# A change to a kernel

A Trainium2 kernel in Tile. Each change is traced through the code before it is run; then its result is given, and at the end why.

## The inputs

From the reference program:

~~~python
D_MODEL = 1024
BATCH = 1
SEQ = 2048
DEPTH = 1
DEC_BATCH = 8
DEC_SEQ = 8
PAST_LEN = 16384
PAGE_SIZE = 128
MIX_WIDTH = D_MODEL
SGU_WIDTH = MIX_WIDTH // 2
SGU_GROUPS = 8
SGU_GROUP_DIM = SGU_WIDTH // SGU_GROUPS
SGU_CHUNK = 128
RET_WIDTH = MIX_WIDTH - SGU_WIDTH
RET_HEADS = 4
RET_DK = RET_WIDTH // RET_HEADS
RET_DV = RET_WIDTH // RET_HEADS
RET_CHUNK = 128
ROPE_THETA = 10000.0
PLE_DIM = 256
RMS_EPS = 1e-6
LN_EPS = 1e-5
IN_WIDTH = 3 * SGU_WIDTH + RET_HEADS * (2 * RET_DK + 2 * RET_DV)
kernel_name = "hybrid_sgu_retention_decode_step"
_drawn_inputs = setup_inputs
def setup_inputs(seed: int = 0) -> dict:
    key = jax.random.key(seed)
    ks = jax.random.split(key, 16)
    f32 = jnp.float32
    nrm = lambda k, shape, s: jax.random.normal(k, shape, f32) * s
    return {
        "x_prompt": nrm(ks[0], (BATCH, SEQ, D_MODEL), 1.0),
        "x_sample": nrm(ks[1], (DEC_BATCH, DEC_SEQ, D_MODEL), 1.0),
        "state_ret": nrm(ks[2], (DEPTH, DEC_BATCH, RET_HEADS, RET_DK, RET_DV), 0.5),
        "p_prompt": nrm(ks[3], (DEPTH, BATCH, SEQ, PLE_DIM), 1.0),
        "p_sample": nrm(ks[4], (DEPTH, DEC_BATCH, DEC_SEQ, PLE_DIM), 1.0),
        "w_in": nrm(ks[5], (DEPTH, D_MODEL, IN_WIDTH), D_MODEL ** -0.5),
        "w_out": nrm(ks[6], (DEPTH, MIX_WIDTH, D_MODEL), MIX_WIDTH ** -0.5),
        "norm_pre": 1.0 + nrm(ks[7], (DEPTH, D_MODEL), 0.05),
        "norm_post": 1.0 + nrm(ks[8], (DEPTH, D_MODEL), 0.05),
        "sgu_w": nrm(ks[9], (DEPTH, SGU_GROUPS, SGU_CHUNK, SGU_CHUNK), SGU_CHUNK ** -0.5),
        "sgu_b": 1.0 + nrm(ks[10], (DEPTH, SGU_GROUPS, SGU_CHUNK), 0.1),
        "sgu_ln": 1.0 + nrm(ks[11], (DEPTH, SGU_WIDTH), 0.05),
        "ret_gn": 1.0 + nrm(ks[12], (DEPTH, RET_HEADS * RET_DV), 0.05),
        "w_ple_proj": nrm(ks[13], (DEPTH, PLE_DIM, D_MODEL), PLE_DIM ** -0.5),
        "w_ple_gate": nrm(ks[14], (DEPTH, D_MODEL, D_MODEL), D_MODEL ** -0.5),
    }
def setup_inputs(seed=0):
    import zlib
    import numpy as np
    out = dict(_drawn_inputs(seed))
    spreads = {}
    factors = {}
    for name, (base, spread) in spreads.items():
        noise = np.random.default_rng([zlib.crc32(name.encode()), seed]).standard_normal(out[name].shape)
        drawn = base * np.exp(spread * noise) if base else spread * noise
        out[name] = __import__('jax').numpy.asarray(drawn.astype(out[name].dtype))
    for name, factor in factors.items():
        out[name] = (out[name] * factor).astype(out[name].dtype)
    return out
~~~

## The kernel

This version passes the check below. Parts that the changes do not touch are left out, as marked.

~~~python
import heapq
import math
from contextlib import ExitStack
import numpy as np
import concourse.bacc as bacc
import concourse.bass as bass
import concourse.tile as tile
from concourse import bass_utils, mybir
from concourse._compat import with_exitstack
F32 = mybir.dt.float32
F32R = mybir.dt.float32r
BF16 = mybir.dt.bfloat16
AF = mybir.ActivationFunctionType
ALU = mybir.AluOpType
ENG = mybir.EngineType
P = 128
D = 1024
KD = 8
NT = 16
TS = 64
SB = 8
SL = 8
PAST = 16384
HEADS = 4
DK = 128
G = 8
RMS_EPS = 1e-6
LN_EPS = 1e-5
GELU_C = math.sqrt(2.0 / math.pi)
GELU_A = 0.044715
SAMPLE = NT
GAMMA = [1.0 - 2.0 ** (-5.0 - h) for h in range(HEADS)]
PH_T = 104
PH_S = 114
PH_U = 74
PH_O = 138
LAG_L = 14
LAG_O = 30
LAG_D = 12
LAG_W = 14
WARM = 36
F_A = 7
F_B = 20
F_0 = 10
F_U = 22
SLOTS = 101
class Stream:
    def __init__(self):
        self.count = 0
        self.live = []
        self.seq = 0
        self.events = []
    def at(self, count, fn):
        self.seq += 1
        heapq.heappush(self.events, (count, self.seq, fn))
    def later(self, lag, fn):
        self.at(self.count + lag, fn)
    def start(self, gen, lag=0):
        self.seq += 1
        item = [self.count + lag, self.seq, gen]
        self.live.append(item)
        return item
    def _step(self, item):
        try:
            lag = next(item[2])
            item[0] = self.count + (lag or 0)
        except StopIteration:
            self.live.remove(item)
    def _due(self):
        while self.events and self.events[0][0] <= self.count:
            heapq.heappop(self.events)[2]()
    def tick(self):
        self.count += 1
        self._due()
        for item in sorted((i for i in self.live if i[0] <= self.count), key=lambda i: (i[0], i[1])):
            self.pe = False
            self._step(item)
            if self.pe:
                break
    def finish(self, item):
        while item in self.live:
            self._step(item)
    def drain(self):
        while self.live or self.events:
            self.tick()
@with_exitstack
def hybrid_step(ctx: ExitStack, tc: tile.TileContext, a: dict):
    nc = tc.nc
    V, S, GP, PE, SY = nc.vector, nc.scalar, nc.gpsimd, nc.tensor, nc.sync
    const = ctx.enter_context(tc.tile_pool(name="const", bufs=1))
    ring = ctx.enter_context(tc.tile_pool(name="ring", bufs=SLOTS))
    work = ctx.enter_context(tc.tile_pool(name="work", bufs=2))
    ps_main = ctx.enter_context(tc.tile_pool(name="ps_main", bufs=4, space=bass.MemoryType.PSUM))
    ps_side = ctx.enter_context(tc.tile_pool(name="ps_side", bufs=4, space=bass.MemoryType.PSUM))
    dram = ctx.enter_context(tc.tile_pool(name="dram", bufs=1, space=bass.MemoryType.DRAM))
    uid = [0]
    def name(s):
        uid[0] += 1
        return f"{s}_{uid[0]}"
    def slot(label, shape, dt=F32):
        return ring.tile(shape, dt, tag="slot", name=name(label))
    def wtile(shape, dt=F32):
        return slot("W", shape, dt)
    def xhalves(shape, dt=F32, label="X"):
        return [slot(label, shape, dt) for _ in range(2)]
    def t2k(shape, dt=F32):
        return slot("t2", shape, dt)
    def t1k(shape, dt=F32):
        return slot("t1", shape, dt)
    def block_rows(n):
        return work.tile([P, D], F32, tag="bt", name=name("bt"), bufs=2)[0:n]
    def tiny(w):
        return work.tile([P, w], F32, tag="tiny", name=name("ti"), bufs=16)
    def zbank():
        return ps_main.tile([P, 512], F32, tag="z", name=name("z"))
    def sbank():
        return ps_side.tile([P, 512], F32, tag="s", name=name("s"))
    f = lambda ap: ap.bitcast(F32)
    specs = dict(npre=[P, KD], mask=[P, HEADS, P], tril=[P, P], cols=[P, 16], sbias=[P, G], retgn=[P, 4], sbias_s=[TS, G], mask_s=[TS, TS], maskb=[P, SB])
    cst = {k: const.tile(s, F32, name="c_" + k) for k, s in specs.items()}
    npre, mask, tril, cols, sbias, retgn, sbias_s, mask_s, maskb = (cst[k] for k in specs)
    wk = {False: cols[:, 0:4], True: cols[0:TS, 4:8]}
    epsd = {False: cols[:, 8:12], True: cols[0:TS, 12:16]}
    rsall = const.tile([P, NT + 1, 6], F32, name="rsall")
    factors = const.tile([P, 3], F32, name="factors")
    for i, v in enumerate((0.5, math.sqrt(GELU_A), GELU_C)):
        GP.memset(factors[:, i : i + 1], v)
    nhalf = const.tile([P, 2], F32, name="nhalf")
    GP.memset(nhalf, -0.5)
    zero = const.tile([P, P], BF16, name="zero")
    GP.memset(zero, 0.0)
    warm = const.tile([P, 1], F32, name="warm")
    S.activation(out=warm, in_=nhalf[:, 0:1], func=AF.Tanh)
    mixT = [dram.tile([4 if t < NT else 2, P, KD, 32], F32, name=f"mixT{t}") for t in range(NT + 1)]
    x2T = [dram.tile([4 if t < NT else 2, P, KD, 32], F32, name=f"x2T{t}") for t in range(NT + 1)]
    xsum = [
        {k: [dram.tile([P, 4, P], F32, name=f"x{k}{j}{i}") for i in "hl"] for k in ("S1", "S2", "S3", "S4")} for j in range(NT // 2)
    ]
    x2d = [dram.tile([P if t < NT else TS, D], F32, name=f"x2d{t}") for t in range(NT + 1)]
    st = Stream()
    np_ = lambda t: TS if t == SAMPLE else P
    def store(dst, src, q=None):
        st.later(LAG_D, lambda: (q or SY).dma_start(out=dst, in_=src))
    def blocks(tile_, src, n):
        parts = src if isinstance(src, list) else [src]
        out = tile_.rearrange("p (b k r) -> p b k r", b=4, r=32)
        by_k, k = out.rearrange("p b k r -> p k b r"), 0
        for part in parts:
            nk = part.shape[1] // P
            V.transpose(out=by_k[:, k : k + nk], in_=part.rearrange("p (k b r) -> p k b r", b=4, r=32))
            k += nk
        return out
    def scatter(dst, src, n, qu=None):
        def go(q):
            (qu or SY).dma_start(
                out=dst[q].rearrange("(b c) k r -> c b k r", b=4), in_=src[32 * q : 32 * q + 32]
            )
        for q in range(n // 32):
            st.later(LAG_D + 3 * q, lambda q=q: go(q))
    def mm(out, l, r, start, stop, again=False):
        st.pe = True
        PE.matmul(out, lhsT=l, rhs=r, start=start, stop=stop, skip_group_check=again)
    def weight_pass(specs):
        table, steps = {}, []
        for spec in specs:
            cell = []
            def load(spec=spec, cell=cell):
                raw = wtile([P, 512])
                SY.dma_start(out=raw, in_=spec[2])
                cell.append(raw)
            def high(spec=spec, cell=cell):
                raw, sc = cell[0], spec[3]
                hi = wtile([P, 512], F32R)
                if sc is None:
                    S.copy(out=hi, in_=raw)
                else:
                    S.activation(out=hi, in_=raw, func=AF.Copy, scale=sc)
                cell.append(hi)
            def low(spec=spec, cell=cell):
                (raw, hi), sc = cell, spec[3]
                lo = wtile([P, 512], F32R)
                if sc is None:
                    V.tensor_tensor(out=lo, in0=raw, in1=f(hi), op=ALU.subtract)
                else:
                    V.scalar_tensor_tensor(out=lo, in0=raw, scalar=sc, in1=f(hi), op0=ALU.mult, op1=ALU.subtract)
                table[spec[0], spec[1]] = (hi, lo)
                cell.clear()
            steps.append((load, high, low))
        return table, steps
    def fill(steps, counts):
        for (load, high, low), c in zip(steps, counts):
            st.at(c - LAG_W, load)
            st.at(c, high)
            st.at(c + 3, low)
    def in_specs(groups):
        return [(g, k, a["w_in"][g, k], npre[:, k : k + 1]) for g in groups for k in range(KD)]
# ... lines 197 to 212 left out
    def load_xT(t):
        src = a["xsT"] if t == SAMPLE else a["xT"][t]
        raw = xhalves([P, 4, np_(t)])
        for h in range(2):
            SY.dma_start(out=raw[h], in_=src[:, 4 * h : 4 * h + 4, :])
        return raw
    def load_tok(t):
        src = a["xs"] if t == SAMPLE else a["x"][t]
        raw = xhalves([P, 512])
        for h in range(2):
            SY.dma_start(out=raw[h][0 : np_(t)], in_=src[:, 512 * h : 512 * h + 512])
        return raw
    def main_mms(t, ops, table, g, ks, bank):
# ... lines 226 to 228 left out
        for i, k in enumerate(ks):
            first, last = i == 0, i == n - 1
            if t == SAMPLE:
                out.append(lambda k=k, first=first: mm(bank[0], op(0, k), table[g, k][0], first, False))
                out.append(lambda k=k, last=last: mm(bank[0], op(0, k), table[g, k][1], False, last))
            else:
                out.append(lambda k=k, first=first: mm(bank[0], op(0, k), table[g, k][0], first, False))
                out.append(lambda k=k: mm(bank[0], op(0, k), table[g, k][1], False, False))
                out.append(lambda k=k, last=last: mm(bank[0], op(1, k), table[g, k][0], False, last))
        return out
    def result_of(t, bank):
        yield 1
        if t != SAMPLE:
            return bank
        c = t2k([TS, 512])
        S.copy(out=c, in_=bank[TS:P, :])
        yield 3
        V.tensor_tensor(out=c, in0=bank[0:TS, :], in1=c, op=ALU.add)
        yield 3
        return c
    def rms_scale(out, ssq, n, scale):
        GP.tensor_scalar(out=out, in0=ssq, scalar1=scale, scalar2=RMS_EPS, op0=ALU.mult, op1=ALU.add)
        GP.tensor_tensor(out=out, in0=out, in1=nhalf[0:n, 0:1], op=ALU.pow)
    sgu = {}
    def sgu_weights():
        raw = xhalves([P, 4, P])
        for h in range(2):
            SY.dma_start(out=raw[h], in_=a["sguT"][:, 4 * h : 4 * h + 4, :])
        yield 20
        his, los = xhalves([P, 4, P], F32R), xhalves([P, 4, P], F32R)
        for h in range(2):
            V.tensor_tensor(out=raw[h], in0=raw[h], in1=tril.unsqueeze(1).broadcast_to([P, 4, P]), op=ALU.mult)
            yield 3
            S.copy(out=his[h], in_=raw[h])
            yield 3
            V.tensor_tensor(out=los[h], in0=raw[h], in1=f(his[h]), op=ALU.subtract)
        sgu["w"] = (his, los)
    def sgu_norm():
        lnw = work.tile([P, 512], F32, tag="lc", name="lnw", bufs=1)
        SY.dma_start(out=lnw, in_=a["sgu_ln"])
        sgu["ln"] = lnw
    def sgu_weights_sample():
        raw = t2k([TS, G, TS])
        SY.dma_start(out=raw, in_=a["sguT_s"])
        yield 16
        V.tensor_tensor(out=raw, in0=raw, in1=mask_s.unsqueeze(1).broadcast_to([TS, G, TS]), op=ALU.mult)
        sgu["ws"] = raw
    def gelu(src, t):
        n = np_(t)
        g = t2k([P, 512])[0:n]
        S.activation(out=g, in_=src, func=AF.Square, scale=rsall[0:n, t, 4:5])
        yield 4
        V.scalar_tensor_tensor(out=g, in0=g, scalar=1.0, in1=src, op0=ALU.add, op1=ALU.mult)
        yield 4
        S.activation(out=g, in_=g, func=AF.Tanh, scale=rsall[0:n, t, 5:6])
        yield 4
        V.scalar_tensor_tensor(out=g, in0=g, scalar=1.0, in1=src, op0=ALU.add, op1=ALU.mult)
        return g
    sbatch = {}
    su_ = {}
    def s_post(t, part, bank):
        n = np_(t)
        src = yield from result_of(t, bank)
        rsh, s2 = rsall[0:n, t, 3:4], rsall[0:n, t, 2:3]
        b = t // 4
        if part == 0:
# ... lines 295 to 300 left out
            fc = tiny(1)[0:n]
            GP.tensor_tensor(out=fc, in0=mv[:, 1:2], in1=rsall[0:n, t, 1:2], op=ALU.add)
            GP.tensor_tensor(out=fc, in0=fc, in1=nhalf[0:n, 0:1], op=ALU.pow)
            yield 6
            V.tensor_scalar(out=w, in0=w, scalar1=mv[:, 0:1], scalar2=fc, op0=ALU.subtract, op1=ALU.mult)
            yield 2
            GP.tensor_tensor(out=w, in0=w, in1=sgu["ln"][0:n], op=ALU.mult)
            yield 7
            if t == SAMPLE:
                store(a["o_sguv"], w)
                sbatch["v", b] = w
            else:
# ... lines 313 to 317 left out
                for q in range(4):
# ... lines 319 to 321 left out
                    yield 1
                    GP.tensor_tensor(out=los[q][:, :, t % 4, :], in0=i, in1=f(o), op=ALU.subtract)
        elif part == 1:
            su_[t] = yield from gelu(src, t)
        else:
            th = t2k([P, 512])[0:n]
            S.activation(out=th, in_=src, func=AF.Tanh, scale=rsh)
            yield 4
            V.scalar_tensor_tensor(out=th, in0=th, scalar=1.0, in1=src, op0=ALU.add, op1=ALU.mult)
# ... lines 331 to 373 left out
        for h in range(2):
            yield 2
            for i in range(2):
                bt = blocks(t2k([P, 512]), [us[h][c][:, i, :] for c in range(2)], P)
                scatter(mixT[4 * b + 2 * h + i][:, :, 0:4, :], bt, P)
                yield 3
    def sgu_sample(uu):
        v = sbatch.pop(("v", SAMPLE // 4))
        ps = sbank()
        for g in range(G):
            c = slice(64 * g, 64 * g + 64)
            mm(ps[0:TS, c], sgu["ws"][:, g, :], v[:, c], True, True)
            yield 0
        yield 1
        for g in range(G):
            c = slice(64 * g, 64 * g + 64)
            V.scalar_tensor_tensor(
                out=uu[:, c], in0=ps[0:TS, c], scalar=sbias_s[:, g : g + 1], in1=uu[:, c], op0=ALU.add, op1=ALU.mult
            )
        scatter(mixT[SAMPLE][:, :, 0:4, :], blocks(t2k([TS, 512]), uu, TS), TS)
    def rms_of_x(t, tok):
        n = np_(t)
        acc2 = tiny(2)[0:n]
        for h in range(2):
            S.activation(out=tok[h][0:n], in_=tok[h][0:n], func=AF.Square, accum_out=acc2[:, h : h + 1])
        yield 6
        r = rsall[0:n, t, 0:1]
        acc = tiny(1)[0:n]
        GP.tensor_tensor(out=acc, in0=acc2[:, 0:1], in1=acc2[:, 1:2], op=ALU.add)
        GP.tensor_scalar(out=acc, in0=acc, scalar1=1.0 / D, scalar2=RMS_EPS, op0=ALU.mult, op1=ALU.add)
        GP.tensor_tensor(out=r, in0=acc, in1=nhalf[0:n, 0:1], op=ALU.pow)
        GP.tensor_tensor(out=rsall[0:n, t, 3:6], in0=factors[0:n], in1=r.broadcast_to([n, 3]), op=ALU.mult)
        GP.tensor_scalar(out=rsall[0:n, t, 1:2], in0=acc, scalar1=4.0 * LN_EPS, scalar2=None, op0=ALU.mult)
        GP.tensor_tensor(out=rsall[0:n, t, 2:3], in0=rsall[0:n, t, 3:4], in1=rsall[0:n, t, 3:4], op=ALU.mult)
    ret = {}
    def r_qk(t, pr, bank, done=False):
        base = st.count - 24
        n = np_(t)
        smp = t == SAMPLE
        src = (bank if done else (yield from result_of(t, bank)))[0:n]
        rs = rsall[0:n, t, 0:1]
        cs = ret.pop(("cs", t))
        v8 = src.rearrange("p (x c) -> p x c", c=64)
        t1, t2 = t2k([P, 4, 2, 64])[0:n], t2k([P, 4, 2, 64])[0:n]
        cosb = cs[0:n, 0:64].unsqueeze(1).broadcast_to([n, 8, 64])
        sinb = cs[0:n, 64:128].unsqueeze(1).broadcast_to([n, 8, 64])
        V.scalar_tensor_tensor(out=t1.rearrange("p x y c -> p (x y) c"), in0=v8, scalar=rs, in1=cosb, op0=ALU.mult, op1=ALU.mult)
        V.scalar_tensor_tensor(out=t2.rearrange("p x y c -> p (x y) c"), in0=v8, scalar=rs, in1=sinb, op0=ALU.mult, op1=ALU.mult)
        yield 6
        qk = t2k([P, 4, 2, 64])[0:n]
        GP.tensor_tensor(out=qk[:, :, 0, :], in0=t1[:, :, 0, :], in1=t2[:, :, 1, :], op=ALU.subtract)
        GP.tensor_tensor(out=qk[:, :, 1, :], in0=t1[:, :, 1, :], in1=t2[:, :, 0, :], op=ALU.add)
        qk = qk.rearrange("p x y c -> p x (y c)")
        w = wk[smp][:, 2 * pr : 2 * pr + 2].unsqueeze(2).broadcast_to([n, 2, P])
        GP.tensor_tensor(out=qk[:, 2:4, :], in0=qk[:, 2:4, :], in1=w, op=ALU.mult)
        ret["k", t] = qk
        ret["at", t] = st.count
        yield 10
        bt = blocks(t2k([P, 512])[0:n], qk.rearrange("p x c -> p (x c)"), n)
        qkT = dram.tile([n // 32, P, 4, 32], F32, tag=f"qkT{n}", name=name("qkT"), bufs=4)
        scatter(qkT, bt, n)
        yield max(0, base + PH_T - LAG_L - st.count)
        raw = t2k([P, n // 32, 4, 32])
        SY.dma_start(out=raw, in_=qkT.rearrange("a p k r -> p a k r"))
        yield LAG_L
        T = t2k([P, 4, n])
        S.copy(out=T.rearrange("p k (a r) -> p a k r", r=32), in_=raw)
        ret["T", t] = (T, st.count + 3)
    def r_vg(t, pr, bank, done=False):
        n = np_(t)
        base = st.count - 48
        src = (bank if done else (yield from result_of(t, bank)))[0:n]
        rs, rsh = rsall[0:n, t, 0:1], rsall[0:n, t, 3:4]
        v = t1k([P, 2, P])[0:n]
        S.activation(out=v.rearrange("p h e -> p (h e)"), in_=src[:, 0:256], func=AF.Copy, scale=rs)
        g = t1k([P, 256])[0:n]
        S.activation(out=g, in_=src[:, 256:512], func=AF.Tanh, scale=rsh)
        yield 4
        V.scalar_tensor_tensor(out=g, in0=g, scalar=1.0, in1=src[:, 256:512], op0=ALU.add, op1=ALU.mult)
        yield max(0, base + PH_U - st.count)
        while ("k", t) not in ret or st.count < ret["at", t] + F_U:
            yield 2
        yield from (r_sample if t == SAMPLE else r_tile)(t, pr, v, g)
    def r_scores(t, msk):
        n = np_(t)
        while ("T", t) not in ret or st.count < ret["T", t][1]:
            yield 2
        T = ret["T", t][0]
        ret["scored"] = st.count
        ps = sbank()[0:n, 0 : 2 * n].rearrange("p (h c) -> p h c", h=2)
        for h in range(2):
            mm(ps[:, h, :], T[:, 2 + h, :], T[:, h, :], True, True)
            yield 0
        yield 1
        s = t1k([P, 2, n])[0:n]
        V.tensor_tensor(out=s, in0=ps, in1=msk, op=ALU.mult)
        ret["S", t] = s
    def r_norm(t, pr, ps, g):
        n = np_(t)
        smp = t == SAMPLE
        yield 1
        stt = tiny(12).rearrange("p (h s) -> p h s", h=2)[0:n]
        mv = tiny(4).rearrange("p (h s) -> p h s", h=2)[0:n]
        for h in range(2):
            V.bn_stats(out=stt[:, h, :], in_=ps[:, h, :])
        for h in range(2):
            V.bn_aggr(out=mv[:, h, :], in_=stt[:, h, :])
        yield 3
        hs = slice(2 * pr, 2 * pr + 2)
        fc = tiny(2)[0:n]
        GP.tensor_tensor(out=fc, in0=mv[:, :, 1], in1=epsd[smp][:, hs], op=ALU.add)
        GP.tensor_tensor(out=fc, in0=fc, in1=nhalf[0:n], op=ALU.pow)
        GP.tensor_scalar(out=fc, in0=fc, scalar1=rsall[0:n, t, 3:4], scalar2=None, op0=ALU.mult)
        yield 6
        o = t1k([P, 2, P])[0:n]
# ... lines 489 to 493 left out
        yield 3
        GP.tensor_tensor(out=o, in0=o, in1=g.rearrange("p (h e) -> p h e", h=2), op=ALU.mult)
        yield 4
        bt = blocks(t1k([P, 256])[0:n], o.rearrange("p h e -> p (h e)"), n)
        scatter(mixT[t][:, :, 4 + 2 * pr : 6 + 2 * pr, :], bt, n)
    def r_tile(t, pr, v, g):
        while ret.get(("turn", pr), 0) != t:
            yield 2
        base = st.count - PH_U
        qk = ret.pop(("k", t))
        pu = sbank()[:, 0:256].rearrange("p (h e) -> p h e", h=2)
        for h in range(2):
            mm(pu[:, h, :], qk[:, 2 + h, :], v[:, h, :], True, True)
            yield 0
        yield 1
# ... lines 509 to 513 left out
        else:
            for h in range(2):
# ... lines 516 to 518 left out
                )
        if t == NT - 1:
            yield 2
            for h in range(2):
                S.mul(out=new[:, h, :], in_=new[:, h, :], mul=GAMMA[2 * pr + h] ** -P)
            store(a["o_stp"][:, 2 * pr : 2 * pr + 2, :], new)
        else:
            ret["st"] = new
        yield max(0, base + PH_S - st.count)
        yield from r_scores(t, mask[:, 2 * pr : 2 * pr + 2, :])
        T = ret.pop(("T", t))[0]
        yield max(0, max(base + PH_O, ret["scored"] + 22) - st.count)
        s = ret.pop(("S", t))
        po = sbank()[:, 0:256].rearrange("p (h e) -> p h e", h=2)
# ... lines 533 to 539 left out
    def r_sample_state(pr):
        ret["maskq"] = wtile([P, SB, TS])
        SY.dma_start(out=ret["maskq"], in_=a["maskq"])
        for h in range(2):
            sts, split = [], []
            for q in range(2):
                s = wtile([P, 4, P])
                SY.dma_start(out=s, in_=a["state"][2 * pr + h, q])
                yield 20
                S.mul(out=s, in_=s, mul=GAMMA[2 * pr + h] ** SL)
                sts.append(s)
                for j in range(2):
                    c = wtile([P, 2, 2, P], F32R)
                    i = s[:, 2 * j : 2 * j + 2, :]
                    S.copy(out=c[:, :, 0, :], in_=i)
                    yield 3
                    V.tensor_tensor(out=c[:, :, 1, :], in0=i, in1=f(c[:, :, 0, :]), op=ALU.subtract)
                    split.append(c)
            yield 4
            ret["sst", h] = (sts, split)
    def masked_queries(qs):
        out = []
        for q in range(2):
            z = wtile([P, 4, 2, TS], F32R)
            for i in range(2):
                GP.tensor_tensor(
                    out=z[:, :, i, :],
                    in0=f(qs[:, i, :]).unsqueeze(1).broadcast_to([P, 4, TS]),
                    in1=ret["maskq"][:, 4 * q : 4 * q + 4, :],
                    op=ALU.mult,
# ... lines 570 to 573 left out
    def r_sample(t, pr, v, g):
        yield max(0, ret["sample", pr] - st.count)
        yield from r_scores(t, mask_s.unsqueeze(1).broadcast_to([TS, 2, TS]))
        T, qk = ret.pop(("T", t))[0], ret.pop(("k", t))
        zs = []
        for h in range(2):
# ... lines 580 to 598 left out
        S.copy(out=o, in_=po[TS:P])
# ... lines 600 to 603 left out
        kc, vc = wtile([P, 2, P], F32R), wtile([P, 4, P], F32R)
        k = qk[:, 2:4, :]
        S.copy(out=kc[0:TS], in_=k)
        S.copy(out=vc[0:TS, 0:2, :], in_=v)
        S.copy(out=vc[TS:P, 0:2, :], in_=v)
# ... lines 609 to 612 left out
        def by_batch(n, i, q):
            z = wtile([P, 4, P], F32R)[0:n]
            GP.tensor_tensor(
                out=z,
                in0=f(vc[0:n, i, :]).unsqueeze(1).broadcast_to([n, 4, P]),
                in1=maskb[0:n, 4 * q : 4 * q + 4].unsqueeze(2).broadcast_to([n, 4, P]),
                op=ALU.mult,
            )
            return z.rearrange("p b e -> p (b e)")
# ... lines 622 to 640 left out
    PRODUCTS = {
# ... lines 642 to 644 left out
    ORDER = ("m1", "m5", "u2", "c12", "u3", "c21", "c11")
    RETENTION = ("m1", "m5", "c11", "u2", "c12", "c21", "u3")
    def fast_weights(src, scale=None):
        table, raws, jobs = {}, {}, []
        def load(r, c, k):
            raw = slot("wraw", [P, 512])
            SY.dma_start(out=raw, in_=src(c, 4 * r + k))
            raws[r, c, k] = raw
        def scaled(r, c, k):
            sc = scale and scale(4 * r + k)
            if sc is not None:
                S.mul(out=raws[r, c, k], in_=raws[r, c, k], mul=sc)
        def job(key, k, raw, needs=(), total=None):
            cell = []
            def high():
                hi = slot("W", [P, 512], F32R)
                S.copy(out=hi, in_=raw())
                cell.append(hi)
            def low():
                lo = slot("W", [P, 512], F32R)
                V.tensor_tensor(out=lo, in0=raw(), in1=f(cell[0]), op=ALU.subtract)
                table[key, k] = (cell[0], lo)
                cell.clear()
            jobs.append(([lambda n=n: load(*n) for n in needs], [lambda n=n: scaled(*n) for n in needs], total, high, low))
        def combine(dst, x, y, op):
            V.tensor_tensor(out=raws[dst], in0=raws[x], in1=raws[y], op=op)
# ... lines 671 to 689 left out
    def fast_fill(jobs, counts):
        for (loads, scales, total, high, low), c in zip(jobs, counts):
            for fn in loads:
                st.at(c - 8 - LAG_W, fn)
            for fn in scales:
                st.at(c - 9, fn)
            if total:
                st.at(c - 7, total)
            st.at(c, high)
            st.at(c + 4, low)
    class Fast:
        first = False
        order = ORDER
        def __init__(self, tiles, tab, source, post, begin, aside, more):
            self.tiles, self.tab, self.source, self.post_, self.begin_ = tiles, tab, source, post, begin
            self.aside, self.more = aside, more
            self.sample = tiles[0] == SAMPLE
            self.raw, self.ops = {}, {}
            self.length = (32 if self.sample else 84) + sum(len(c) for c in aside)
        def load(self):
            for i, h in ((0, 0), (0, 1)) if self.sample else ((0, 0), (1, 0), (1, 1), (0, 1)):
                t = self.tiles[i]
                raw = slot("X", [P, np_(t) // 32, 4, 32])
                SY.dma_start(out=raw, in_=self.source[t].rearrange("a p k r -> p a k r")[:, :, 4 * h : 4 * h + 4, :])
                self.raw[i, h] = raw
        def split(self, key, raw):
            if self.sample:
                cat = slot("A", [P, 4, P], F32R)
                hi, lo, ops = cat[:, :, 0:TS], cat[:, :, TS:P], (cat,)
            else:
                hi, lo = ops = slot("A", [P, 4, P], F32R), slot("A", [P, 4, P], F32R)
            if raw.shape[1] != 4 or len(raw.shape) == 4:
                hi, lo = (o.rearrange("p k (a r) -> p a k r", r=32) for o in (hi, lo))
            S.copy(out=hi, in_=raw)
            yield 4
            V.tensor_tensor(out=lo, in0=raw, in1=f(hi), op=ALU.subtract)
            self.ops[key] = ops
        def total(self, x, y, op):
            out = slot("sum", [P, 4, 4, 32])
            V.tensor_tensor(out=out, in0=x, in1=y, op=op)
            return out
# ... lines 731 to 755 left out
        def begin(self):
            if self.begin_:
                self.begin_(self.tiles)
        def need(self, key):
            while key not in self.ops:
                assert self.prepping in st.live
                st._step(self.prepping)
        def main(self):
            return self.main_sample() if self.sample else self.main_pair()
# ... lines 765 to 772 left out
                        def go(x=x, y=y, b=b, k=k, j=j, new=new):
                            self.need(x)
                            start, stop = k == 0 and j == 0, k == 3 and j == 2
                            if start and new:
                                banks[b] = zbank() if b in "ac" else sbank()
                            hi, lo = self.ops[x]
                            wh, wl = self.tab[y, k]
                            mm(banks[b], (hi, hi, lo)[j][:, k, :], (wh, wl, wh)[j], start and new, stop, not new)
# ... lines 781 to 785 left out
        def after(self, p, banks):
            t0, t1 = self.tiles
            c = self.parts = getattr(self, "parts", {})
            yield 1
            def copy(key, b):
                c[key] = slot("C", [P, 512])
                S.copy(out=c[key], in_=banks[b])
            def add(key, b, t, part):
                V.tensor_tensor(out=c[key], in0=banks[b], in1=c[key], op=ALU.add)
                st.start(self.post_(t, part, c[key]), 1)
# ... lines 796 to 836 left out
                        def go(i=i, x=x, y=y, b=b, k=k, j=j):
                            self.need(x)
                            first, last = i < 2 and k == 0 and j == 0, k == 3 and j == 1
                            if first:
                                banks[b] = zbank()
                            mm(banks[b], self.ops[x][0][:, k, :], self.tab[y, k][j], first, last, i >= 2)
# ... lines 843 to 847 left out
    def spill_sums(j):
# ... lines 849 to 857 left out
        ]
        for key, raw, total in todo:
            total()
            yield 8
# ... lines 862 to 865 left out
            yield 10
            for o, d in zip((hi, lo), xsum[j][key]):
                store(d, f(o))
            yield 14
    class FastR(Fast):
        def __init__(self, tiles, tab, pr, order):
            self.pr, self.order = pr, order
            Fast.__init__(self, tiles, tab, None, self.finished, None, [], None)
        def finished(self, t, part, src):
            return (r_vg, r_qk)[part](t, self.pr, src, True)
        def load(self):
            for t in self.tiles:
                cs = work.tile([P, P], F32, tag="cs", name=name("cs"), bufs=5)
                SY.dma_start(out=cs[0 : np_(t)], in_=a["cs"][t, 0 : np_(t)])
                ret["cs", t] = cs
        def prep(self):
# ... lines 882 to 891 left out
            def fetch(x):
                if x in half:
                    i, h = half[x]
                    raws[x] = slot("X", [P, 4, P])
                    SY.dma_start(out=raws[x], in_=a["xT"][self.tiles[i]][:, 4 * h : 4 * h + 4, :])
                else:
                    ops = slot("A", [P, 4, P], F32R), slot("A", [P, 4, P], F32R)
                    for o, d in zip(ops, xsum[self.tiles[0] // 2][x]):
                        SY.dma_start(out=f(o), in_=d)
                    self.ops[x] = ops
            fetch(keys[0])
# ... lines 903 to 915 left out
    def c1_post(t, part, bank):
        src = (yield from result_of(t, bank))[0 : np_(t)]
# ... lines 918 to 922 left out
        junk = t2k([P, 512])[0:n]
        S.activation(out=junk, in_=src, func=AF.Square, accum_out=acc[:, part : part + 1])
        if part == 0:
            return
        yield 5
        r = tiny(1)[0:n]
        GP.tensor_tensor(out=r, in0=acc[:, 0:1], in1=acc[:, 1:2], op=ALU.add)
        rms_scale(r, r, n, 1.0 / D)
        yield 6
# ... lines 932 to 944 left out
    def c2_begin(tiles):
        def load():
            for t in tiles:
                for g in (1, 0):
                    tl = slot("x2", [P, 512])[0 : np_(t)]
                    SY.dma_start(out=tl, in_=x2d[t][:, 512 * g : 512 * g + 512])
                    c2["x2", t, g] = tl
        st.later(40 if 15 in tiles else 68, load)
    def c2_operands(tiles):
        raws = []
        for t in tiles:
            raw = t1k([P, 2, P])[:, :, 0 : np_(t)]
            SY.dma_start(out=raw, in_=(a["psT"] if t == SAMPLE else a["pT"][t]))
            raws.append(raw)
        yield 14
# ... lines 960 to 970 left out
    def c2_post(t, g, src):
        th = src[0 : np_(t)]
        S.activation(out=th, in_=th, func=AF.Tanh, scale=0.5)
        c2["th", t, g] = th
        yield 1
# ... lines 976 to 992 left out
                def go(k=k, j=j):
                    ops = c2["p", t]
                    if k == j == 0:
                        bank[0] = sbank()
                    wh, wl = tabP[g, k]
                    l, r, n = ((ops[0], (wh, wl)[j], 2) if t == SAMPLE else ((ops[0], ops[0], ops[1])[j], (wh, wl, wh)[j], 3))
                    mm(bank[0], l[:, k, :], r, k == j == 0, k == 1 and j == n - 1)
# ... lines 1000 to 1002 left out
    class Unit:
        def __init__(self, kind, tiles, tables, pr=None):
            self.kind, self.tiles, self.tab, self.pr = kind, tiles, tables, pr
            self.raw, self.ops = {}, {}
            self.first = False
            full = tiles[0] != SAMPLE
            self.length = {"S": 72 if full else 48, "R": 48 if full else 32, "C": 48 if full else 32}[kind] * len(tiles)
        def load(self):
            for t in self.tiles:
                if self.kind == "C":
                    self.raw[t] = xhalves([P, np_(t) // 32, 4, 32])
                    for h in range(2):
                        src = mixT[t].rearrange("a p k r -> p a k r")[:, :, 4 * h : 4 * h + 4, :]
                        SY.dma_start(out=self.raw[t][h], in_=src)
                    continue
                self.raw[t] = load_xT(t)
                if self.kind == "R":
                    cs = work.tile([P, P], F32, tag="cs", name=name("cs"), bufs=5)
                    SY.dma_start(out=cs[0 : np_(t)], in_=a["cs"][t, 0 : np_(t)])
                    ret["cs", t] = cs
                else:
                    self.raw["tok", t] = load_tok(t)
        def prep(self):
            for t in self.tiles:
                self.ops[t] = yield from split_cols(self.raw.pop(t), t, GP if self.kind == "S" else V)
                if self.kind == "S":
                    yield 2
                    yield from rms_of_x(t, self.raw["tok", t])
                    if t == SAMPLE:
                        st.start(sgu_weights_sample())
        def begin(self):
            if self.kind == "C":
                t = self.tiles[0]
                def load():
                    c1["tok", t] = load_tok(t)
                st.later(20, load)
        def main(self):
            kind, seq = self.kind, []
            def group(t, ops, g, ks, post, new_bank=zbank):
                bank = [None]
                mms = main_mms(t, ops, self.tab, g, ks, bank)
                first = mms[0]
                def begin():
                    bank[0] = new_bank()
                    first()
                out = [(c, None) for c in [begin] + mms[1:]]
                out[-1] = (out[-1][0], lambda: st.start(post(bank[0])))
                return out
            opsof = lambda key: _Lazy(self.ops, key)
            if kind == "S":
                for part in range(3):
# ... lines 1054 to 1058 left out
                    if len(per) == 1:
                        seq += per[0]
                    else:
                        for k in range(KD):
                            for p in per:
                                seq += p[3 * k : 3 * k + 3]
            elif kind == "C":
                t = self.tiles[0]
                for g in range(2):
                    seq += group(t, opsof(t), g, range(KD), lambda b, g=g: c1_post(t, g, b))
            else:
                t, pr = self.tiles[0], self.pr
                seq += group(t, opsof(t), 3 + 2 * pr, range(KD), lambda b: r_qk(t, pr, b))
                seq += group(t, opsof(t), 4 + 2 * pr, range(KD), lambda b: r_vg(t, pr, b))
            return seq
    class _Lazy:
        def __init__(self, d, k):
            self.d, self.k = d, k
        def __getitem__(self, i):
            return self.d[self.k] if i == 0 else None
    order = list(range(8)) + [SAMPLE] + list(range(8, NT))
    pairs = [[2 * j, 2 * j + 1] for j in range(NT // 2)]
    tabS, fillS = weight_pass(in_specs([1, 0, 2]))
    class Remap:
        def __getitem__(self, gk):
            return tabS[[1, 0, 2][gk[0]], gk[1]]
    tabR0, stepsR0 = weight_pass(in_specs([3, 4]))
    tabR1, jobsR1 = fast_weights(lambda c, k: a["w_in"][6 - c, k], lambda k: npre[:, k : k + 1])
    tabC1, stepsC1 = weight_pass([(g, k, a["w_out"][g, k], retgn[:, k - 4 : k - 3] if k > 3 else None) for g in range(2) for k in range(KD)])
    tabC2, jobsC2 = fast_weights(lambda c, k: a["w_gate"][c, k])
    tabP, stepsP = weight_pass([(g, k, a["w_ple"][g, k], None) for g in range(2) for k in range(2)])
    unitsS = [Unit("S", [0, 1, 2], Remap())] + [Unit("S", [t], Remap()) for t in order[3:]]
    unitsS[0].first = True
    unitsR0 = [Unit("R", [t], tabR0, 0) for t in [0, 1, 2, SAMPLE] + list(range(3, NT))]
    unitsR1 = [FastR(p, tabR1, 1, RETENTION if j else ORDER) for j, p in enumerate(pairs)] + [FastR([SAMPLE], tabR1, 1, ORDER)]
    unitsC1 = [Unit("C", [t], tabC1) for t in list(range(9)) + [SAMPLE] + list(range(9, NT))]
    unitsC2, before = [], []
    for j, tiles in enumerate(pairs[:4] + [[SAMPLE]] + pairs[4:]):
        aside = [ple_products(*tg) for tg in before]
        if tiles[0] == SAMPLE:
            before = [(SAMPLE, 1), (SAMPLE, 0)]
        else:
            t0, t1 = tiles
            before = [(t0, 1), (t1, 1), (t1, 0), (t0, 0)]
        if j == 8:
            own = [ple_products(*tg) for tg in before]
            aside = (aside + [[]] * 4)[0:4] + [own[0], own[1] + own[2] + own[3]]
        unitsC2.append(Fast(tiles, tabC2, x2T, c2_post, c2_begin, aside, c2_operands))
    units = unitsS + unitsR0 + unitsR1 + unitsC1 + unitsC2
    begin, c = {}, 0
    for u in units:
        begin[u] = c
        c += u.length
    with tc.manual_schedule(engines={ENG.PE, ENG.SP, ENG.Activation, ENG.DVE, ENG.Pool}):
        idle = sbank()
        for _ in range(WARM):
            PE.matmul(idle[:, 0:P], lhsT=zero, rhs=zero, start=True, stop=True)
        u0 = units[0]
        for t in u0.tiles:
            u0.ops[t] = [(slot("A", [P, 4, P], F32R), slot("A", [P, 4, P], F32R)) for _ in range(2)]
        def x_part(t, q):
            s = slice(2 * q, 2 * q + 2)
            raw = t1k([P, 2, P])
            SY.dma_start(out=raw, in_=a["xT"][t, :, s, :])
            hi, lo = u0.ops[t][q // 2]
            s = slice(2 * (q % 2), 2 * (q % 2) + 2)
            S.copy(out=hi[:, s, :], in_=raw)
            GP.tensor_tensor(out=lo[:, s, :], in0=raw, in1=f(hi[:, s, :]), op=ALU.subtract)
        for q in range(4):
            for j in range(2):
                load, high, low = fillS[2 * q + j]
                x_part(u0.tiles[j], q)
                load()
                if q == j == 0:
                    SY.dma_start(out=npre, in_=a["npre"])
                high()
                low()
            x_part(u0.tiles[2], q)
        def first_rms(t):
            tok = load_tok(t)
            st.start(rms_of_x(t, tok), 10)
        for j in range(16):
            st.at(F_A * j + F_0, fillS[8 + j][0])
            st.at(F_A * j + F_B + F_0, fillS[8 + j][1])
            st.at(F_A * j + F_B + F_0 + 3, fillS[8 + j][2])
        for j in range(3):
            st.at(24 + 14 * j, lambda j=j: first_rms(j))
        st.at(66, sgu_norm)
        for j, key in enumerate(list(specs)[1:]):
            st.at(90 + 5 * j, lambda key=key: SY.dma_start(out=cst[key], in_=a[key]))
        st.start(sgu_weights(), 150)
        first8 = lambda u2: [begin[u2] + 12 * j for j in range(8)]
        fill(stepsR0, [begin[unitsS[-1]] + 8 + 4 * j for j in range(8)] + [begin[unitsS[-1]] + 40 + 5 * j for j in range(8)])
        for j in range(NT // 2):
            st.start(spill_sums(j), 350 + 190 * j)
        last = begin[unitsR0[-1]]
        fast_fill(jobsR1, [last - 22 * (17 - j) for j in range(17)] + [last + 8 + 9 * j for j in range(11)])
        last = begin[unitsR1[-2]]
        fill(stepsC1, [last - 80 + 20 * j for j in range(6)] + [last + 44 + 8 * j for j in range(10)])
        for pr, u in ((0, unitsR0[3]), (1, unitsC1[1])):
            ret["sample", pr] = begin[u] + (PH_U if pr == 0 else 0)
            st.start(r_sample_state(pr), begin[u] - 96)
        last = begin[unitsC1[-1]]
        fast_fill(jobsC2, [last - 20 * (21 - j) for j in range(21)] + [last + 8 + 10 * j for j in range(7)])
        fill(stepsP, [last + 90 + 10 * j for j in range(4)])
        def c1_norm():
            ret["npost"] = xhalves([P, 512], label="npost")
            for h in range(2):
                SY.dma_start(out=ret["npost"][h], in_=a["npost"][:, 512 * h : 512 * h + 512])
        st.at(begin[unitsC1[0]] - 20, c1_norm)
        def start_prep(u):
            u.prepping = st.start(u.prep())
        for i, u in enumerate(units):
            if i == 0:
                continue
            if isinstance(u, FastR):
                lead = 48, 46
            elif isinstance(u, Fast):
                lead = 92, 54
            elif i == 1:
                lead = begin[u] - 118, begin[u] - 136
            elif i == 2:
                lead = begin[u] - 202, begin[u] - begin[units[1]]
            else:
                lead = begin[u] - begin[units[i - 2]], begin[u] - begin[units[i - 1]]
            st.at(begin[u] - lead[0], u.load)
            st.at(begin[u] - lead[1], lambda u=u: start_prep(u))
        for i, u in enumerate(units):
            assert st.count == begin[u]
            if isinstance(u, Unit) and i:
                st.finish(u.prepping)
            u.begin()
            for c, hook in u.main():
# ... lines 1192 to 1196 left out
def host_layout(x_prompt, x_sample, state_ret, p_prompt, p_sample, w_in, w_out, norm_pre, norm_post,
                sgu_w, sgu_b, sgu_ln, ret_gn, w_ple_proj, w_ple_gate):
    c = np.ascontiguousarray
    A = lambda v: np.asarray(v)
    x = A(x_prompt)[0].reshape(NT, P, D)
    xs = A(x_sample).reshape(TS, D)
    arr = {}
    arr["x"] = c(x)
    arr["xs"] = c(xs)
    arr["xT"] = c(x.reshape(NT, P, KD, P).transpose(0, 3, 2, 1))
    arr["xsT"] = c(xs.reshape(TS, KD, P).transpose(2, 1, 0))
    w = A(w_in)[0]
    groups = [w[:, 0:512], w[:, 512:1024], w[:, 1024:1536]]
    for pr in range(2):
# ... lines 1211 to 1217 left out
    rep = lambda v: c(np.tile(A(v)[0][None], (P, 1)))
# ... lines 1219 to 1222 left out
    arr["sguT_s"] = c(np.tile(sw[:, :SL, :SL].transpose(2, 0, 1), (SB, 1, SB)))
    sb = A(sgu_b)[0]
    arr["sbias"] = c(sb.T)
    arr["sbias_s"] = c(np.tile(sb[:, :SL].T, (SB, 1)))
    s0 = A(state_ret)[0]
    arr["state"] = c(s0.reshape(2, 4, HEADS, DK, DK).transpose(2, 0, 3, 1, 4))
    arr["pT"] = c(A(p_prompt)[0, 0].reshape(NT, P, 2, P).transpose(0, 3, 2, 1))
    arr["psT"] = c(A(p_sample)[0].reshape(TS, 2, P).transpose(2, 1, 0))
    return arr
def constants():
    arr = {}
    ex = -np.arange(64, dtype=np.float32) / np.float32(64)
    inv = (10000.0 ** ex.astype(np.float64)).astype(np.float32)
    cs = np.zeros((NT + 1, P, P), np.float32)
    for t in range(NT + 1):
        pos = np.arange(P) + P * t if t < NT else PAST + np.arange(P) % SL
        ang = (pos.astype(np.float32)[:, None] * inv[None]).astype(np.float64)
        cs[t, :, 0:64], cs[t, :, 64:128] = np.cos(ang), np.sin(ang)
# ... lines 1241 to 1249 left out
    arr["maskb"] = (j[:, None] % TS // SL == np.arange(SB)[None]).astype(np.float32)
    arr["maskq"] = np.ascontiguousarray(np.broadcast_to(arr["maskb"].T[None, :, 0:TS], (P, SB, TS)))
    cols = np.zeros((P, 16), np.float64)
    for o, (idx, cl, more) in enumerate(((j, P, P), (j % SL, SL, 0))):
        cols[:, 4 * o : 4 * o + 4] = gam[None] ** (more + cl - 1.0 - idx[:, None]) * DK ** -0.5
        cols[:, 8 + 4 * o : 12 + 4 * o] = LN_EPS / gam[None] ** (2.0 * (idx[:, None] - cl + 1.0))
    arr["cols"] = cols.astype(np.float32)
    return arr
OUTS = {
    "o_y": (NT, P, D),
    "o_ys": (TS, D),
    "o_stp": (DK, HEADS, DK),
# ... lines 1262 to 1264 left out
def kernel(**inputs):
# ... lines 1266 to 1269 left out
    for k, v in arrays.items():
        aps[k] = nc.dram_tensor(k, v.shape, mybir.dt.from_np(v.dtype), kind="ExternalInput").ap()
    for k, shp in OUTS.items():
        aps[k] = nc.dram_tensor(k, shp, F32, kind="ExternalOutput").ap()
    with tile.TileContext(nc) as tc:
        hybrid_step(tc, aps)
    if not nc.is_finalized():
        nc.finalize()
    res = bass_utils.run_bass_kernel_spmd(nc, [arrays], core_ids=[0])
    out = res.results[0]
    y = np.asarray(out["o_y"]).reshape(1, NT * P, D)
    ys = np.asarray(out["o_ys"]).reshape(SB, SL, D)
    stp = np.ascontiguousarray(np.asarray(out["o_stp"]).transpose(1, 0, 2))[None, None]
# ... lines 1283 to 1286 left out
~~~

## The check

Each version is built for the chip and then run in the instruction-level simulator with its race detector on. The run must end, and the outputs must be finite and agree with the reference within bounds. A version can fail by a data race, a semaphore race, a deadlock, NaN or inf, wrong values, a read of memory that it has not written, or a refusal by the build. The simulator fills memory that was never written with NaN and refuses most reads of bytes that still belong to an earlier tile. Tile gives a tile its slot at its first write; tiles of one tag take their slots in the order in which the code first writes them, while other ready work may be reordered; a deadlock over slots is found when the kernel is built. The race detector takes semaphore waits and drains, with what follows from them, as order. Queue order serves between TensorE's matmuls and transposes, except in the row-tile case below; on another engine it does not order a compute instruction's write after an earlier compute instruction's read, whatever the distance. It also counts as data races, when nothing orders them, two engines on one PSUM bank and 32-partition quadrant, reads included; two matmuls from different row tiles of one tiling mode into one bank and quadrant; and two Pool instructions in which different Q7 cores both read or both write the same 16 partitions, the cores being counted from each operand's start partition. A wait on an engine's compute instruction covers its earlier compute instructions. Most reads of SBUF or PSUM bytes last written under another tensor's name are refused, padding included.

## Change 1, to the kernel above

~~~diff
--- before.py
+++ after.py
@@ -30,10 +30,10 @@
 GELU_A = 0.044715
 SAMPLE = NT
 GAMMA = [1.0 - 2.0 ** (-5.0 - h) for h in range(HEADS)]
-PH_T = 104
-PH_S = 114
+PH_T = 108
+PH_S = 122
 PH_U = 74
-PH_O = 138
+PH_O = 146
 LAG_L = 14
 LAG_O = 30
 LAG_D = 12
@@ -121,7 +121,7 @@
     npre, mask, tril, cols, sbias, retgn, sbias_s, mask_s, maskb = (cst[k] for k in specs)
     wk = {False: cols[:, 0:4], True: cols[0:TS, 4:8]}
     epsd = {False: cols[:, 8:12], True: cols[0:TS, 12:16]}
-    rsall = const.tile([P, NT + 1, 6], F32, name="rsall")
+    rsall = const.tile([P, NT + 1, 10], F32, name="rsall")
     factors = const.tile([P, 3], F32, name="factors")
     for i, v in enumerate((0.5, math.sqrt(GELU_A), GELU_C)):
         GP.memset(factors[:, i : i + 1], v)
@@ -404,12 +404,12 @@
         GP.tensor_tensor(out=r, in0=acc, in1=nhalf[0:n, 0:1], op=ALU.pow)
         GP.tensor_tensor(out=rsall[0:n, t, 3:6], in0=factors[0:n], in1=r.broadcast_to([n, 3]), op=ALU.mult)
         GP.tensor_scalar(out=rsall[0:n, t, 1:2], in0=acc, scalar1=4.0 * LN_EPS, scalar2=None, op0=ALU.mult)
+        GP.tensor_tensor(out=rsall[0:n, t, 6:10], in0=wk[t == SAMPLE], in1=r.broadcast_to([n, 4]), op=ALU.mult)
         GP.tensor_tensor(out=rsall[0:n, t, 2:3], in0=rsall[0:n, t, 3:4], in1=rsall[0:n, t, 3:4], op=ALU.mult)
     ret = {}
     def r_qk(t, pr, bank, done=False):
         base = st.count - 24
         n = np_(t)
-        smp = t == SAMPLE
         src = (bank if done else (yield from result_of(t, bank)))[0:n]
         rs = rsall[0:n, t, 0:1]
         cs = ret.pop(("cs", t))
@@ -424,8 +424,6 @@
         GP.tensor_tensor(out=qk[:, :, 0, :], in0=t1[:, :, 0, :], in1=t2[:, :, 1, :], op=ALU.subtract)
         GP.tensor_tensor(out=qk[:, :, 1, :], in0=t1[:, :, 1, :], in1=t2[:, :, 0, :], op=ALU.add)
         qk = qk.rearrange("p x y c -> p x (y c)")
-        w = wk[smp][:, 2 * pr : 2 * pr + 2].unsqueeze(2).broadcast_to([n, 2, P])
-        GP.tensor_tensor(out=qk[:, 2:4, :], in0=qk[:, 2:4, :], in1=w, op=ALU.mult)
         ret["k", t] = qk
         ret["at", t] = st.count
         yield 10
@@ -443,9 +441,11 @@
         n = np_(t)
         base = st.count - 48
         src = (bank if done else (yield from result_of(t, bank)))[0:n]
-        rs, rsh = rsall[0:n, t, 0:1], rsall[0:n, t, 3:4]
+        rsh = rsall[0:n, t, 3:4]
         v = t1k([P, 2, P])[0:n]
-        S.activation(out=v.rearrange("p h e -> p (h e)"), in_=src[:, 0:256], func=AF.Copy, scale=rs)
+        for h in range(2):
+            w = rsall[0:n, t, 6 + 2 * pr + h : 7 + 2 * pr + h]
+            S.activation(out=v[:, h, :], in_=src[:, P * h : P * h + P], func=AF.Copy, scale=w)
         g = t1k([P, 256])[0:n]
         S.activation(out=g, in_=src[:, 256:512], func=AF.Tanh, scale=rsh)
         yield 4
@@ -1089,7 +1089,7 @@
     tabP, stepsP = weight_pass([(g, k, a["w_ple"][g, k], None) for g in range(2) for k in range(2)])
     unitsS = [Unit("S", [0, 1, 2], Remap())] + [Unit("S", [t], Remap()) for t in order[3:]]
     unitsS[0].first = True
-    unitsR0 = [Unit("R", [t], tabR0, 0) for t in [0, 1, 2, SAMPLE] + list(range(3, NT))]
+    unitsR0 = [Unit("R", [t], tabR0, 0) for t in list(range(5)) + [SAMPLE] + list(range(5, NT))]
     unitsR1 = [FastR(p, tabR1, 1, RETENTION if j else ORDER) for j, p in enumerate(pairs)] + [FastR([SAMPLE], tabR1, 1, ORDER)]
     unitsC1 = [Unit("C", [t], tabC1) for t in list(range(9)) + [SAMPLE] + list(range(9, NT))]
     unitsC2, before = [], []
@@ -1154,8 +1154,8 @@
         last = begin[unitsR0[-1]]
         fast_fill(jobsR1, [last - 22 * (17 - j) for j in range(17)] + [last + 8 + 9 * j for j in range(11)])
         last = begin[unitsR1[-2]]
-        fill(stepsC1, [last - 80 + 20 * j for j in range(6)] + [last + 44 + 8 * j for j in range(10)])
-        for pr, u in ((0, unitsR0[3]), (1, unitsC1[1])):
+        fill(stepsC1, [last - 80 + 20 * j for j in range(6)] + [last + 60 + 7 * j for j in range(10)])
+        for pr, u in ((0, unitsR0[5]), (1, unitsC1[1])):
             ret["sample", pr] = begin[u] + (PH_U if pr == 0 else 0)
             st.start(r_sample_state(pr), begin[u] - 96)
         last = begin[unitsC1[-1]]
~~~

### Trace

1. The diff, hunk by hunk.
   - `PH_T` 104→108, `PH_S` 114→122, `PH_O` 138→146: counts at which retention steps are emitted, affecting `slot` ring lifetimes.
   - `rsall` grows from 6 to 10 columns in pool `const`.
   - `rms_of_x` gains a Pool `tensor_tensor` writing `rsall[0:n, t, 6:10]` from `wk[...]` (columns of `cols`) and `r`.
   - `r_qk` loses `smp` and the Pool multiply of the k half by `w`.
   - `r_vg` replaces one ACT copy of 256 columns by two of 128, each with a scale from `rsall` columns 6..9.
   - `unitsR0` moves SAMPLE from index 3 to index 5, and the `r_sample_state` loop follows with `unitsR0[5]`.
   - `stepsC1` late fill counts go from `last + 44 + 8*j` to `last + 60 + 7*j`.

2. The phase constants. `r_qk` has `base = st.count - 24` and yields until `base + PH_T - LAG_L`, then loads `raw`, yields 14 and writes `T`. `r_scores` does not depend on the numbers alone, since it loops on `while ("T", t) not in ret or st.count < ret["T", t][1]`. `r_tile` pops `S` only after `yield from r_scores`. These dependencies on `T` and `S` therefore hold with the new values. Slots for `v`, `g`, `qk`, `T` live up to 8 counts longer in a ring of 101; the total cannot be formed because `prep`, `after` and `spill_sums` are partly left out. Slot order stays a residual risk with no printed fault.

3. `rsall` size. 17·6·4 = 408 bytes per partition becomes 17·10·4 = 680, a growth of 272 bytes. The old slices `0:1`, `1:2`, `2:3`, `3:6` keep their columns, and `6:10` overlaps none of them. No index goes past 10: the largest is `7 + 2*1 + 1 = 10` as an exclusive end.

4. Is the new Pool instruction legal? `wk[False] = cols[:, 0:4]` is [128,4]; `wk[True] = cols[0:TS, 4:8]` is [64,4]; `n` is 128 or 64 to match; `r.broadcast_to([n, 4])` matches; the output is [n,4]. All are F32 in SBUF, all starting at partition 0. Legality closes. Its neighbour above on Pool writes `r` and the same cores read the same partitions; Tile adds the dependency waits from the tile accesses.

5. Who writes `cols` before this read? `cols` is `cst["cols"]`, allocated in `const` with no memset. The opening block issues a DMA only for `npre` (`if q == j == 0`). The others are issued by `for j, key in enumerate(list(specs)[1:])` with `st.at(90 + 5 * j, ...)`. The order is mask (j=0, count 90), tril (j=1, 95), cols (j=2, 100). So the DMA into `cols` is emitted at count 100.

6. When does `rms_of_x` first run? `st.at(24 + 14 * j, lambda j=j: first_rms(j))` gives counts 24, 38, 52. `first_rms` ends with `st.start(rms_of_x(t, tok), 10)`, so the generators first step at 34, 48, 62. The first step issues the two Square activations and does `yield 6`; the second step, at 40, 54 and 68, emits all the Pool work, including the new read of `cols[:, 0:4]`. Tiles 0, 1 and 2 thus read `cols` in code written 60, 46 and 32 counts before its DMA.

7. Could the second step slip past count 100? `tick` runs every due event and then steps due live items, breaking only when one has set `st.pe`. Before the first group ends in unit 0, the live generators are these three; `sgu_weights` starts at 150, and the first post hook waits for the last matmul of a part. Unit 0 has 216 matmuls in three parts of 72, interleaved in threes per k, so tile 0's first part ends near count 66. `s_post` part 0 issues no visible matmul (part of it is left out), and `rms_of_x` issues none. Nothing shown delays the steps at 40 and 54. The lines that call `tick` are left out, but the main loop asserts `st.count == begin[u]` at each unit, so one count per main matmul is fixed.

8. Could Tile reorder the DMA ahead of the read? Dependencies follow the order in which the code touches the tile. A read written first and a write written later form a write-after-read, so the later DMA must wait for the read rather than feed it. The region runs under `tc.manual_schedule`, which also names SP and Pool among its engines. The read at count 40 therefore has no earlier writer under any schedule: `cols` has no other writer in the printed lines. Before this change, the printed first uses of `cols` were `wk` in `r_qk` and `epsd` in `r_norm`, both in R units, long after count 100; the new line moves the first read early.

9. What follows from the read? `rsall[:, 0..2, 6:10]` would come from bytes never written, NaN in the simulator, and would scale `v` for tiles 0 to 2 in `r_vg`, hence the retained state of all later prompt tiles. The first event, though, is the read of unwritten memory itself. A tile that also has no slot before its first write could instead stop the build, but the cause is the same access.

10. Remaining places. In `r_vg`, head h of pair pr uses column `6 + 2*pr + h`, the same `wk` column as the removed `2*pr : 2*pr + 2`. The product k·w·v is unchanged whether w sits on k or on v: in `pu` it is a sum over tokens of k times v, and in the scores times v the factor of the same token moves across. `src[:, P*h : P*h+P]` for h = 0, 1 covers 0:256, and `v[:, h, :]` covers the tile. The arithmetic holds, given a correct column.

11. `unitsR0[5]` is SAMPLE in `[0..4, SAMPLE, 5..]`, so the state preparation matches. `stepsC1`: with `last = begin[unitsR1[-2]]`, C1 begins at last + 84 + 32 = last + 116. Step 6 (g 0, k 6) is ready at 63, step 7 at 70. Step 15 (g 1, k 7) has `low` at 60 + 63 + 3 = 126, needed near 116 + 24 + 21 = 161. This closes.

12. Forecast. The certain fault is the Pool read of `cols` at counts 40, 54 and 68, ahead of its only load at 100. It is met first, in unit 0, on every schedule. NaN in outputs would be its consequence, and ring pressure from later phases is only possible. The expected failure is a read of never-written memory.

Verdict before the run: it reads memory that it has not written, or goes out of bounds (chance of passing: 4 in 100).

### Result

The version read memory that it had not written, or went out of bounds.

~~~text
RuntimeError: Attempt to read data for sbuf tensor c_cols_75 (id: 9) accessed memory that's uninitialized
~~~

## Trying a fix

Steps 5, 6 and 8 of the trace already found this: c_cols_75 is the tile `cols`, whose only load is emitted at count 100, while the new line of `rms_of_x` reads it from count 40. The load has to come before that first read; the other tables keep their counts.

~~~diff
--- before.py
+++ after.py
@@ -1146,5 +1146,5 @@
         st.at(66, sgu_norm)
         for j, key in enumerate(list(specs)[1:]):
-            st.at(90 + 5 * j, lambda key=key: SY.dma_start(out=cst[key], in_=a[key]))
+            st.at(20 if key == "cols" else 90 + 5 * j, lambda key=key: SY.dma_start(out=cst[key], in_=a[key]))
         st.start(sgu_weights(), 150)
         first8 = lambda u2: [begin[u2] + 12 * j for j in range(8)]
~~~

The load of `cols` is now emitted at count 20, before the reads at 40, 54 and 68, so each read gets a wait on a real writer. It takes no new slot, and the remaining table loads stay where they were. A small risk is another order on the SP queue. The larger one is a fault that the first read hid, in the later phases or in left-out lines that use `v`; the printed arithmetic is consistent, which favours a pass. Chance of passing: 86 in 100.

The patched version passed the check.

The run confirms that emitting the load of `cols` at count 20 removes the fault and that the rest of the change passes with it; the patched version was not run on a chip. The patch cures the fault and gives up no part of the change. "each read gets a wait" is too much: the Pool read at 40 needs it, and the later ones are covered by it. The load could also stand beside that of `npre`.

## Why change 1 failed

The deciding rule, that memory must be written before it is read, comes from the check and the message: Tile orders accesses as the code writes them, so a load written after a read can only be ordered behind it. In the passing kernel the printed uses of `cols` stand in `r_qk` and `r_norm`, long after its load.

A chip would be harmed too, as the code shows: stale SBUF bytes would scale `v` of tiles 0 to 2 (not run).

The trace in hindsight. Steps 5 and 6 decided it, and the gaps of 60, 46 and 32 recount correctly. Step 4 has one false statement: "Its neighbour above on Pool writes `r`". The instruction just above writes `rsall[0:n, t, 1:2]`; `r` is written three Pool instructions before the new one, and the line between writes columns 3:6. Nothing in the finding depends on it. Step 9's possibility that a tile without a slot "could instead stop the build" is settled: the simulator reported the read. Steps 2 and 7 lean on left-out lines and say so. The ring-pressure doubt, the moved scale and the new `stepsC1` counts are settled as harmless to the check, since the patched version, which differs from the failing one only in the count of this load, passed.

To carry over. When a change makes an early-running generator read a constant, compare the count at which that constant's load is emitted with the count at which the generator's reading step is first emitted, lags and yields included.
